# A change to a kernel

A Trainium2 kernel in Tile. Each change is traced through the code before it is run; then its result is given, and at the end why.

## The inputs

From the reference program:

~~~python
D_MODEL = 1024
BATCH = 1
SEQ = 512
DEPTH = 2
RET_HEADS = 8
RET_DK = 64
RET_DV = 128
RET_CHUNK = 128
RET_THETA = 10000.0
DSA_HEADS = 8
DSA_DIM = 64
ROT_DIM = DSA_DIM // 4
ROPE_THETA = 500000.0
IDX_HEADS = 4
IDX_DIM = 64
TOPK_MAX = 256
Q_BLOCK = 128
RWKV_HEADS = 8
RWKV_DIM = 64
DECAY_LORA = 64
AAA_LORA = 64
GATE_LORA = 128
RWKV_GN_EPS = 64e-5
D_FF = 2816
RMS_EPS = 1e-6
NEG_INF = -1e30
N_BRANCH = 3
RET_WIDTH = RET_HEADS * RET_DV
DSA_WIDTH = DSA_HEADS * DSA_DIM
RWKV_WIDTH = RWKV_HEADS * RWKV_DIM
RET_SIZES = (RET_HEADS * RET_DK, RET_HEADS * RET_DK, RET_HEADS * RET_DV, RET_HEADS * RET_DV)
DSA_SIZES = (DSA_HEADS * DSA_DIM, DSA_DIM, DSA_DIM, IDX_HEADS * IDX_DIM, IDX_DIM, IDX_HEADS)
RWKV_SIZES = (RWKV_WIDTH, RWKV_WIDTH, RWKV_WIDTH, DECAY_LORA, AAA_LORA, GATE_LORA)
GATE_COLS = N_BRANCH * D_MODEL
GROUP_SIZES = (sum(RET_SIZES), sum(DSA_SIZES), sum(RWKV_SIZES), GATE_COLS)
N_IN = sum(GROUP_SIZES)
_drawn_inputs = setup_inputs
def setup_inputs(seed: int = 0) -> dict:
    key = jax.random.key(seed)
    ks = iter(jax.random.split(key, 32))
    L, D = DEPTH, D_MODEL
    def normal(shape, scale):
        return jax.random.normal(next(ks), shape, jnp.float32) * scale
    def gain(shape):
        return 1.0 + normal(shape, 0.02)
    decay_base = jnp.tile(jnp.linspace(-6.0, 1.0, RWKV_DIM, dtype=jnp.float32), RWKV_HEADS)
    return {
        'x': normal((BATCH, SEQ, D), 1.0),
        'norm_ffa': gain((L, D)),
        'ffa_w_in': normal((L, D, 2 * D_FF), D ** -0.5),
        'ffa_w_out': normal((L, D_FF, D), D_FF ** -0.5),
        'norm_mix': gain((L, D)),
        'w_in': normal((L, D, N_IN), D ** -0.5),
        'rwkv_mu': jax.random.uniform(next(ks), (L, sum(RWKV_SIZES)), jnp.float32, 0.05, 0.95),
        'rwkv_w0': decay_base[None, :] + normal((L, RWKV_WIDTH), 0.1),
        'rwkv_w2': normal((L, DECAY_LORA, RWKV_WIDTH), 0.1 * DECAY_LORA ** -0.5),
        'rwkv_a0': normal((L, RWKV_WIDTH), 0.1),
        'rwkv_a2': normal((L, AAA_LORA, RWKV_WIDTH), 0.5 * AAA_LORA ** -0.5),
        'rwkv_g2': normal((L, GATE_LORA, RWKV_WIDTH), GATE_LORA ** -0.5),
        'rwkv_k_k': 0.85 + normal((L, RWKV_WIDTH), 0.02),
        'rwkv_k_a': 1.0 + normal((L, RWKV_WIDTH), 0.02),
        'rwkv_r_k': normal((L, RWKV_HEADS, RWKV_DIM), 0.1),
        'rwkv_ln_w': gain((L, RWKV_WIDTH)),
        'rwkv_ln_b': normal((L, RWKV_WIDTH), 0.02),
        'p_ret': normal((L, RET_WIDTH, D), RET_WIDTH ** -0.5),
        'p_dsa': normal((L, DSA_WIDTH, D), DSA_WIDTH ** -0.5),
        'p_rwkv': normal((L, RWKV_WIDTH, D), RWKV_WIDTH ** -0.5),
        'w_out': normal((L, D, D), D ** -0.5),
        'norm_ffb': gain((L, D)),
        'ffb_w_in': normal((L, D, 2 * D_FF), D ** -0.5),
        'ffb_w_out': normal((L, D_FF, D), D_FF ** -0.5),
        'norm_final': gain((D,)),
    }
def setup_inputs(seed=0):
    import zlib
    import numpy as np
    out = dict(_drawn_inputs(seed))
    spreads = {}
    factors = {'norm_ffa': 3.083,
     'rwkv_w2': 8.0,
     'rwkv_a0': 3.303,
     'rwkv_k_k': 23.832,
     'rwkv_k_a': 5.677,
     'rwkv_ln_w': 21.695,
     'rwkv_ln_b': 20.966,
     'norm_ffb': 4.545,
     'norm_final': 8.14}
    for name, (base, spread) in spreads.items():
        noise = np.random.default_rng([zlib.crc32(name.encode()), seed]).standard_normal(out[name].shape)
        drawn = base * np.exp(spread * noise) if base else spread * noise
        out[name] = __import__('jax').numpy.asarray(drawn.astype(out[name].dtype))
    for name, factor in factors.items():
        out[name] = (out[name] * factor).astype(out[name].dtype)
    return out
~~~

## The kernel

This version passes the check below. Parts that the changes do not touch are left out, as marked.

~~~python
from collections import deque
from contextlib import ExitStack, contextmanager
import concourse.bass as bass
import numpy as np
from concourse import mybir
P = 128
F32 = mybir.dt.float32
F32R = mybir.dt.float32r
I32 = mybir.dt.int32
BF16 = mybir.dt.bfloat16
AF = mybir.ActivationFunctionType
ALU = mybir.AluOpType
T = 512
D = 1024
KC = 8
DFF = 2816
NF = DFF // P
class Core:
    def __init__(self, tc, ctx):
        self.tc, self.nc, self.ctx = tc, tc.nc, ctx
        self.n = 0
        self.early = deque()
        self.level = {"rec": 0, "front": 100000, "split": 200000, "norm": 400000, "late": 800000}
        pool = lambda n, **kw: ctx.enter_context(tc.tile_pool(name=n, bufs=1, **kw))
        self.psp = pool("psp", space=bass.MemoryType.PSUM)
        self.cp = pool("cp")
        self.wp = pool("wp")
        self.xp = pool("xp")
        self.dp = pool("dp", space=bass.MemoryType.DRAM)
    def nm(self, s):
        self.n += 1
        return f"{s}_{self.n}"
    def ps(self, tag="f"):
        return self.psp.tile([P, T], F32, tag=tag, name=self.nm("ps" + tag), bufs={"d": 4, "r": 2, "f": 2}[tag])
    def dram(self, sh, tag, bufs=1):
        return self.dp.tile(sh, F32, tag=tag, name=self.nm(tag), bufs=bufs)
    def split(self, x, hi, lo):
        self.nc.scalar.activation(hi, x, AF.Copy)
        self.nc.vector.tensor_tensor(out=lo, in0=x, in1=hi.bitcast(F32), op=ALU.subtract)
    def load(self, src, n):
        raw = self.wp.tile([P, T], F32, tag="raw", name=self.nm("raw"), bufs=4)
        self.nc.sync.dma_start(raw[:, :n], src)
        return raw
    def wslot(self, src, n):
        raw = self.early.popleft() if self.early else self.load(src, n)
        hi = self.wp.tile([P, T], F32R, tag="whi", name=self.nm("whi"), bufs=3)
        lo = self.wp.tile([P, T], F32R, tag="wlo", name=self.nm("wlo"), bufs=3)
        with self.at("split"):
            self.split(raw[:, :n], hi[:, :n], lo[:, :n])
        return hi, lo
    @contextmanager
    def at(self, level):
        s, self.tc.cur_priority = self.tc.cur_priority, self.level[level]
        yield
        self.level[level], self.tc.cur_priority = self.tc.cur_priority, s
    def turn(self, out, x):
        return self.nc.tensor.transpose(out, x, self.ident)
    def run(self, gen):
        while True:
            try:
                next(gen)
            except StopIteration as e:
                return e.value
    def mm3(self, out, a, b, start, stop):
        nc = self.nc
        (ah, al), (bh, bl) = a, b
        nc.tensor.matmul(out, ah, bh, start=start, stop=False)
        yield
        nc.tensor.matmul(out, ah, bl, start=False, stop=False)
        yield
        nc.tensor.matmul(out, al, bh, start=False, stop=stop)
        yield
    def dense(self, w, x):
        yield True
        pt = self.ps("d")
        n = len(x)
        for s0 in range(0, n, 4):
            nk = min(4, n - s0)
            hi, lo = self.wslot(w[:, s0:s0 + nk, :].rearrange("p k f -> p (k f)"), nk * P)
            for k in range(nk):
                f = slice(k * P, k * P + P)
                yield from self.mm3(pt, (hi[:, f], lo[:, f]), x[s0 + k], s0 + k == 0, s0 + k == n - 1)
        return pt
    def dense_tok(self, w, n, evac):
        yield True
        pts = [self.ps("d") for _ in range(4)]
        for k in range(KC):
            hi, lo = self.wslot(w[:, k, :], n)
            xh, xl = self.xg[k]
            for t in range(4):
                f = slice(t * P, t * P + P)
                yield from self.mm3(pts[t][:, :n], (xh[:, f], xl[:, f]), (hi[:, :n], lo[:, :n]), k == 0, k == KC - 1)
        for t in range(4):
            evac(t, pts[t][:, :n])
    def rsqrt(self, x, sh, p, tag):
        nc = self.nc
        y = p.tile(sh, F32, tag=tag + "y", name=self.nm(tag), bufs=1)
        t = p.tile(sh, F32, tag=tag + "t", name=self.nm(tag), bufs=1)
        nc.vector.tensor_scalar(out=y.bitcast(I32), in0=x.bitcast(I32), scalar1=-0.5, scalar2=float(0x5F3759DF),
                                op0=ALU.mult, op1=ALU.add)
        for _ in range(3):
            nc.vector.tensor_tensor(out=t, in0=y, in1=y, op=ALU.mult)
            nc.vector.scalar_tensor_tensor(out=t, in0=t, scalar=-0.5, in1=x, op0=ALU.mult, op1=ALU.mult)
            nc.vector.scalar_tensor_tensor(out=y, in0=t, scalar=1.5, in1=y, op0=ALU.add, op1=ALU.mult)
        return y
    def prep(self, x, c, gi, p):
        nc = self.nc
        g = self.gains[:, gi, c:c + 1]
        hi = self.xp.tile([P, T], F32R, tag=f"xh{c}", name=self.nm("xh"))
        lo = self.xp.tile([P, T], F32R, tag=f"xl{c}", name=self.nm("xl"))
        nc.scalar.activation(hi, x, AF.Copy, scale=g)
        nc.vector.scalar_tensor_tensor(out=lo, in0=x, scalar=g, in1=hi.bitcast(F32), op0=ALU.mult, op1=ALU.subtract)
        if c == 0:
            self.xg = []
        self.xg.append((hi, lo))
        self.square(x, c, p)
    def square(self, x, c, p):
        nc = self.nc
        sq = p.tile([P, T], F32, tag="sq", name=self.nm("sq"), bufs=2)
        nc.scalar.activation(sq, x, AF.Square)
        if 0 < c < KC - 1:
            nc.gpsimd.tensor_tensor(out=sq, in0=sq, in1=self.ssq[0], op=ALU.add)
        self.ssq = [self.ssq[0], sq] if c == KC - 1 else [sq]
    def rstd(self, p, keep=True):
        nc = self.nc
        pt = self.ps()
        for i, sq in enumerate(self.ssq):
            for t in range(4):
                nc.tensor.matmul(pt[:, 4 * i + t:4 * i + t + 1], sq[:, t * P:(t + 1) * P], self.ones[:, :1], start=True, stop=True)
        ms = p.tile([P, 4], F32, tag="ms", name=self.nm("ms"))
        nc.vector.tensor_scalar(out=ms, in0=pt[:, :4], scalar1=1.0 / D, scalar2=1e-6, op0=ALU.mult, op1=ALU.add)
# ... lines 132 to 134 left out
        for t in range(4):
            self.turn(pb[:, t * P:t * P + P], self.rs[:, t:t + 1].to_broadcast([P, P]))
        if not keep:
            return pb
        self.rb = self.xp.tile([P, T], F32, tag="rb", name=self.nm("rb"))
        nc.scalar.activation(self.rb, pb, AF.Copy)
    def ffn(self, xT, w_in, w_out, out_cb, done):
        nc, tc = self.nc, self.tc
        with tc.tile_pool(name=self.nm("ffn"), bufs=1, reuse_waits="tile") as fp:
            tl = lambda tag, bufs=1, dt=F32: fp.tile([P, T], dt, tag=tag, name=self.nm(tag), bufs=bufs)
            act = []
            for j in range(NF):
                pg, pu = self.run(self.dense(w_in[j], self.xg)), self.run(self.dense(w_in[NF + j], self.xg))
                g, u, s = tl("g", 2), tl("u", 2), tl("s", 2)
                nc.vector.tensor_tensor(out=g, in0=pg, in1=self.rb, op=ALU.mult)
                nc.scalar.activation(s, g, AF.Tanh, scale=0.5)
                nc.vector.scalar_tensor_tensor(out=s, in0=s, scalar=1.0, in1=g, op0=ALU.add, op1=ALU.mult)
                nc.vector.tensor_tensor(out=u, in0=pu, in1=self.rb, op=ALU.mult)
                nc.gpsimd.tensor_tensor(out=u, in0=s, in1=u, op=ALU.mult)
                hi, lo = tl(f"ah{j}", dt=F32R), tl(f"al{j}", dt=F32R)
                self.split(u, hi, lo)
                act.append((hi, lo))
            for o in range(KC):
                pt = self.run(self.dense(w_out[o], act))
                nc.vector.scalar_tensor_tensor(out=xT[o], in0=pt, scalar=0.25, in1=xT[o], op0=ALU.mult, op1=ALU.add)
                out_cb(o, fp)
            done(fp)
C0 = float(np.exp(np.float64(-0.5)))
MU, W0, A0, KK, KA, RK, LNW, LNB, NPAR = 0, 14, 18, 22, 26, 30, 34, 38, 42
AHEAD, BEHIND = 18, 24
class Rwkv:
    def __init__(self, K, pool, par, w2a2, g2, cst, y_out):
        self.K, self.nc, self.tc, self.p = K, K.nc, K.tc, pool
        self.cst, self.y_out = cst, y_out
        self.gate, self.done = None, False
        nc = self.nc
        self.par = self.t("par", [P, NPAR])
        nc.sync.dma_start(self.par, par)
        raw = self.t("tha")
        nc.sync.dma_start(raw, w2a2)
        self.wa = self.stack(raw)
        self.g2 = self.t("g2")
        nc.sync.dma_start(self.g2, g2)
        self.bones = self.t("bones", [P, P], dt=F32R)
        nc.vector.tensor_copy(self.bones, cst["bones"])
        self.omm = self.t("omm", [P, 14])
        nc.vector.tensor_scalar(out=self.omm, in0=self.par[:, MU:MU + 14], scalar1=-1.0, scalar2=1.0, op0=ALU.mult, op1=ALU.add)
        self.hwa = self.t("hwa", [P, 8])
        nc.vector.tensor_scalar(out=self.hwa, in0=self.par[:, W0:W0 + 8], scalar1=0.5, scalar2=None, op0=ALU.mult)
        self.hka = self.t("hka", [P, 4])
        nc.vector.tensor_scalar(out=self.hka, in0=self.par[:, KA:KA + 4], scalar1=0.5, scalar2=None, op0=ALU.mult)
        self.oka = self.t("oka", [P, 4])
        nc.vector.tensor_scalar(out=self.oka, in0=self.hka, scalar1=-1.0, scalar2=1.0, op0=ALU.mult, op1=ALU.add)
        self.nkk = self.t("nkkc", [P, 4])
        nc.vector.tensor_scalar(out=self.nkk, in0=self.par[:, KK:KK + 4], scalar1=-1.0, scalar2=None, op0=ALU.mult)
    def t(self, tag, sh=(P, T), bufs=1, dt=F32):
        return self.p.tile(list(sh), dt, tag=tag, name=self.K.nm(tag), bufs=bufs)
    def stack(self, x):
        nc, r = self.nc, []
        for h in range(2):
            s, o = slice(64 * h, 64 * h + 64), slice(64 - 64 * h, 128 - 64 * h)
            y = self.t(f"stack{h}", dt=F32R)
            nc.scalar.activation(y[s], x[s], AF.Copy)
            nc.vector.tensor_tensor(out=y[o], in0=x[s], in1=y[s].bitcast(F32), op=ALU.subtract)
            r.append(y)
        return r
    def wide(self, h, ch):
        nc, s, z = self.nc, slice(64 * h, 64 * h + 64), self.K.ps("r")
        nc.tensor.matmul(z, self.wa[h][:, ch], self.lh[h], start=True, stop=False)
        nc.tensor.matmul(z, self.wa[h][s, ch], self.ll[s], start=False, stop=True)
        return z
    def shift(self, b, ps, out):
        nc = self.nc
        with self.K.at("rec"):
            pt = self.t("P", [P, T + 1], bufs=2)
            nc.gpsimd.memset(pt[:, 0:1], 0.0)
            nc.vector.tensor_tensor(out=pt[:, 1:], in0=ps, in1=self.K.rb, op=ALU.mult)
            nc.scalar.activation(out, pt[:, 1:], AF.Copy, scale=self.omm[:, b:b + 1])
            nc.vector.scalar_tensor_tensor(out=out, in0=pt[:, :T], scalar=self.par[:, MU + b:MU + b + 1], in1=out,
                                           op0=ALU.mult, op1=ALU.add)
    def lora(self, blk):
        nc = self.nc
        la, self.sg = self.t("bc"), self.t("sg")
        self.lh, self.ll = [self.t(f"lh{h}", dt=F32R) for h in range(2)], self.t("ll", dt=F32R)
        self.shift(12, (yield from blk(12)), la)
        self.shift(13, (yield from blk(13)), self.sg)
        with self.K.at("rec"):
            nc.scalar.activation(la[0:64, :], la[0:64, :], AF.Tanh)
            for h in range(2):
                s = slice(64 * h, 64 * h + 64)
                for o in (slice(0, 64), slice(64, 128)):
                    nc.scalar.activation(self.lh[h][o], la[s], AF.Copy)
                nc.vector.tensor_tensor(out=self.ll[s], in0=la[s], in1=self.lh[h][s].bitcast(F32), op=ALU.subtract)
            nc.scalar.activation(self.sg, self.sg, AF.Tanh, scale=0.5)
            nc.gpsimd.tensor_scalar(out=self.sg, in0=self.sg, scalar1=0.5, scalar2=0.5, op0=ALU.mult, op1=ALU.add)
    def front(self, p, blk):
        r, k, v = (self.t(n) for n in "rkv")
        for b, x in ((4 + p, k), (p, r), (8 + p, v)):
            self.shift(b, (yield from blk(b)), x)
        self.rkv = r, k, v
    def pairs(self, blk):
        K = self.K
        with K.at("front"):
            K.run(self.lora(blk))
            K.run(self.front(0, blk))
        self.blk = blk
        d = [None] * 5
        for s in range(5):
            streams = []
            if s < 4:
                streams.append([0.0, self.ahead(d, s), AHEAD])
            if s:
                streams.append([0.0, self.behind(d[s - 1]), BEHIND])
            while streams:
                e = min(streams, key=lambda x: x[0])
                try:
                    with K.at("rec"):
                        next(e[1])
                    e[0] += 1 / e[2]
                except StopIteration:
                    streams.remove(e)
        self.done = True
    def ahead(self, d, p):
        d[p] = self.front2(p, *self.rkv)
        yield
        yield from self.mid(d[p])
    def behind(self, d):
        yield from self.chain(d)
        self.post(d)
    def front2(self, p, r, k, v):
        nc, K, c = self.nc, self.K, self.cst
        par = self.par
        col = lambda a, i=p: a[:, i:i + 1]
        v3 = lambda a: a.rearrange("p (c t) -> p c t", c=8)
        ch = slice(p * P, (p + 1) * P)
        zw = self.wide(0, ch)
        cum = self.t("cum", [P, 8, 65])
# ... lines 272 to 276 left out
        E = self.t("E", [P, 8, 65])
# ... lines 278 to 318 left out
        bk = self.t("bk", [P, 8, P])
# ... lines 320 to 326 left out
        return dict(p=p, v=v, bv=bv, st=st, bk=bk, gch=gch)
    def mid(self, d):
        nc, K, c = self.nc, self.K, self.cst
        st, bk, v = d["st"], d["bk"], d["v"]
        zb = d["zb"] = self.t("zb", [P, 8, P], 2)
        for q in range(2):
            for h in range(2):
# ... lines 334 to 336 left out
                for i in range(4):
                    ck = 4 * q + i
                    zl = nc.tensor.matmul(z[:, i * P:(i + 1) * P], bk[s, ck, :], st[h][s, ck, :], start=True, stop=True)
                yield
                z3 = z.rearrange("p (i t) -> p i t", i=4)
# ... lines 342 to 344 left out
                nc.vector.tensor_tensor(out=st[h][o, cs, :], in0=z3[o], in1=mk[o], op=ALU.mult)
        with self.tc.issue_after(zl.ins):
            bt = d["bt"] = self.t("bkt", [P, 8, P], 2)
            for q in range(2):
                pt = K.ps("r")
                for i in range(4):
                    K.turn(pt[:, i * P:(i + 1) * P], bk[:, 4 * q + i, :])
                nc.scalar.activation(bt[:, 4 * q:4 * q + 4, :], pt.rearrange("p (c t) -> p c t", c=4), AF.Copy)
            sv = d["sv"] = [self.t("sv0", [P, 8, 64], 2), self.t("sv1", [P, 8, 64], 2)]
            pv = K.ps("r")
            for i in range(4):
                self.gate = K.turn(pv[:, i * P:(i + 1) * P], v[:, i * P:(i + 1) * P])
            pv4 = pv.rearrange("p (i h d) -> p i h d", i=4, h=2)
            for h in range(2):
                o = slice(64 - 64 * h, 128 - 64 * h)
                for par in range(2):
                    src = pv4[64 * par:64 * par + 64, :, h, :]
                    nc.scalar.activation(sv[h].rearrange("p (i e) d -> p i e d", e=2)[o, :, par, :], src, AF.Copy)
                nc.gpsimd.memset(sv[h][64 * h:64 * h + 64, 0, :], 0.0)
        if d["p"] < 3:
            with K.at("front"):
                K.run(self.front(d["p"] + 1, self.blk))
        yield
        dn = K.dram([4, 8, 32, 32], "dn", 2)
        N = self.t("N", [P, 32, 32])
        for h in range(2):
            for b in range(2):
                src = zb[64 * h + 32 * b:64 * h + 32 * b + 32, :, 64 * h + 32 * b:64 * h + 32 * b + 32]
                nc.sync.dma_start(dn[2 * h + b].rearrange("c s t -> s c t"), src)
        nc.sync.dma_start(N, dn.rearrange("b c s t -> (b c) s t")[None].to_broadcast([4, 32, 32, 32]))
        X = self.t("cum", [P, 8, 32])
        tmp = self.t("E", [P, 8 * 31])
        nc.sync.dma_start(X, c["idg"])
        for u in range(31):
            n, w = u // 4 + 1, 31 - u
            tv = tmp[:, :n * w].rearrange("p (s j) -> p s j", s=n)
            nc.gpsimd.tensor_tensor(out=tv, in0=X[:, 0:n, u:u + 1].to_broadcast([P, n, w]),
# ... lines 382 to 385 left out
        dx = K.dram([4, 8, 32, 32], "dx", 2)
        nc.sync.dma_start(dx.rearrange("b c (i g) t -> g (b c) i t", g=4), X)
        mt = d["mt"] = self.t("mt", [P, 8, 64], 2)
        m1 = self.t("m1", [P, 8, 32])
        for h in range(2):
            a = 64 * h
            for b in range(2):
                nc.sync.dma_start(mt[a + 32 * b:a + 32 * b + 32, :, 32 * b:32 * b + 32], dx[2 * h + b].rearrange("c s t -> s c t"))
            nc.vector.transpose(m1[a:a + 32].rearrange("p c t -> p (c t)"), mt[a:a + 32, :, 0:32])
            nc.gpsimd.memset(mt[a + 32:a + 64, :, 0:32], 0.0)
        pc = K.ps("r")
        cc = m1
        for h in range(2):
            a = 64 * h
            for ck in range(8):
                mm = nc.tensor.matmul(pc[a + 32:a + 64, ck * 32:ck * 32 + 32], zb[a:a + 32, ck, a + 32:a + 64], m1[a:a + 32, ck, :],
                                 start=True, stop=True)
            yield
            nc.scalar.activation(cc[a + 32:a + 64], pc[a + 32:a + 64, :256].rearrange("p (c t) -> p c t", c=8), AF.Copy)
# ... lines 405 to 409 left out
    def chain(self, d):
        nc, K = self.nc, self.K
        st, zb, mt, bt, sv, gch = (d[x] for x in ("st", "zb", "mt", "bt", "sv", "gch"))
        Y = d["Y"] = self.t("Y", [P, 8, 64])
        for ck in range(8):
# ... lines 415 to 418 left out
            X = self.t("cx", [P, P], bufs=2)
# ... lines 420 to 431 left out
            if ck < 7:
                B = self.t("cb", [P, 64], bufs=2)
# ... lines 434 to 448 left out
    def post(self, d):
        nc, K, p = self.nc, self.K, d["p"]
# ... lines 451 to 463 left out
        for q in range(2):
# ... lines 465 to 467 left out
            for h in range(2):
                s = slice(64 * h, 64 * h + 64)
                src = pt.rearrange("p (c t) -> p c t", c=4)[0:64, :, 64 - 64 * h:128 - 64 * h]
                nc.vector.tensor_scalar(out=y3[s, 4 * q:4 * q + 4, :], in0=src, scalar1=par[s, LNW + p:LNW + p + 1],
                                        scalar2=par[s, LNB + p:LNB + p + 1], op0=ALU.mult, op1=ALU.add)
        nc.gpsimd.tensor_tensor(out=y, in0=y, in1=d["bv"], op=ALU.add)
        pg = K.ps("r")
        with self.tc.issue_after(last.ins):
            nc.tensor.matmul(pg, self.g2[:, p * P:(p + 1) * P], self.sg, start=True, stop=True)
        nc.vector.tensor_tensor(out=y, in0=y, in1=pg, op=ALU.mult)
        self.y_out(p, y)
RG = [1.0 - 2.0 ** (-5.0 - h) for h in range(8)]
class Ret:
    def __init__(self, K, pool, cst, y_out):
        self.K, self.nc, self.tc, self.p, self.c, self.y_out = K, K.nc, K.tc, pool, cst, y_out
        self.gate = None
    def t(self, tag, sh=(P, T), bufs=1):
        return self.p.tile(list(sh), F32, tag=tag, name=self.K.nm(tag), bufs=bufs)
    def quarter(self, q, w):
        K, nc, c = self.K, self.nc, self.c
        X = [None] * 4
        kd = self.t("kd", [P, 4, P])
        self.dm, self.qdec = self.t("dm", [P, 2, P]), self.t("qdec", [P, P])
        nc.sync.dma_start(self.dm, c["dmask"][:, 2 * q:2 * q + 2, :])
        nc.sync.dma_start(self.qdec, c["qdec"][:, q, :])
        def evac(t, ps):
            x = X[t] = self.t("X", bufs=4)
            nc.scalar.activation(x, ps, AF.Copy, scale=K.rs[:, t:t + 1])
            x4 = x[:, 0:256].rearrange("p (h e d) -> p h e d", h=4, e=2)
            m = self.t("m", [P, 4, 2, 32])
            ss = c["rss"][:, t, :].rearrange("p (e d) -> p e d", e=2)
            for e in range(2):
                nc.gpsimd.tensor_tensor(out=m[:, :, e, :], in0=x4[:, :, 1 - e, :],
                                        in1=ss[:, e:e + 1, :].to_broadcast([P, 4, 32]), op=ALU.mult)
            x3 = x[:, 0:256].rearrange("p (h d) -> p h d", h=4)
            nc.vector.tensor_tensor(out=x3, in0=x3, in1=c["rcc"][:, t:t + 1, :].to_broadcast([P, 4, 64]), op=ALU.mult)
            nc.vector.tensor_tensor(out=x3, in0=x3, in1=m.rearrange("p h e d -> p h (e d)"), op=ALU.add)
            nc.gpsimd.tensor_tensor(out=kd[:, t, :].rearrange("p (h d) -> p h d", h=2), in0=x3[:, 2:4, :],
                                    in1=c["kdec"][:, 2 * q:2 * q + 2, None].to_broadcast([P, 2, 64]), op=ALU.mult)
        yield from K.dense_tok(w, 512, evac)
        with ExitStack() as es:
            if self.gate:
                es.enter_context(self.tc.issue_after(self.gate.ins))
            self.heads(q, X, kd)
    def heads(self, q, X, kd):
        K, nc, c = self.K, self.nc, self.c
        pk = K.ps()
        for j in range(3):
            for h in range(2):
                s = slice(64 * h, 64 * h + 64)
                kv = nc.tensor.matmul(pk[s, j * P:j * P + P], kd[:, j, s], X[j][:, 256 + P * h:384 + P * h], start=True, stop=True)
        S = self.t("S", [P, 3, P])
        nc.scalar.activation(S[:, 0, :], pk[:, 0:P], AF.Copy)
        for j in (1, 2):
            nc.vector.scalar_tensor_tensor(out=S[:, j, :], in0=S[:, j - 1, :], scalar=c["cdec"][:, q:q + 1],
                                           in1=pk[:, j * P:j * P + P], op0=ALU.mult, op1=ALU.add)
        qT, kT, qd = self.t("qT"), self.t("kT"), self.t("qd")
        for o, dst in ((0, qT), (P, kT)):
            pt = K.ps()
            for t in range(4):
                K.turn(pt[:, t * P:t * P + P], X[t][:, o:o + P])
            nc.scalar.activation(dst, pt, AF.Copy)
        nc.gpsimd.tensor_tensor(out=qd.rearrange("p (c i) -> p c i", c=4), in0=qT.rearrange("p (c i) -> p c i", c=4),
                                in1=self.qdec[:, None, :].to_broadcast([P, 4, P]), op=ALU.mult)
        sT = []
        for h in range(2):
            s = slice(64 * h, 64 * h + 64)
            pt = K.ps()
            for j in range(4):
                f = slice(j * P, j * P + P)
                last = nc.tensor.matmul(pt[:, f], kT[s, f], qT[s, f], start=True, stop=True)
            x = self.t("sT", bufs=2)
            nc.vector.tensor_tensor(out=x.rearrange("p (c i) -> p c i", c=4), in0=pt.rearrange("p (c i) -> p c i", c=4),
# ... lines 541 to 543 left out
        o = []
        with self.tc.issue_after(last.ins), self.tc.issue_after(kv.ins):
            for h in range(2):
                s = slice(64 * h, 64 * h + 64)
                pt = K.ps()
                for j in range(4):
                    f = slice(j * P, j * P + P)
                    nc.tensor.matmul(pt[:, f], sT[h][:, f], X[j][:, 256 + P * h:384 + P * h], start=True, stop=j == 0)
                    if j:
                        nc.tensor.matmul(pt[:, f], qd[s, f], S[s, j - 1, :], start=False, stop=True)
                x = self.t("o", bufs=2)
                nc.scalar.activation(x, pt, AF.Copy)
# ... lines 556 to 571 left out
class Dsa:
    def __init__(self, K, pool, cst, y_out):
        self.K, self.nc, self.tc, self.p, self.c, self.y_out = K, K.nc, K.tc, pool, cst, y_out
    def t(self, tag, sh=(P, T), bufs=1, dt=F32):
        return self.p.tile(list(sh), dt, tag=tag, name=self.K.nm(tag), bufs=bufs)
    def parts(self, pt, h, tag):
        nc = self.nc
        hi, lo = self.t(tag + "h", dt=F32R), self.t(tag + "l", dt=F32R)
        s = slice(64 * h, 64 * h + 64)
        for o in (slice(0, 64), slice(64, 128)):
            nc.scalar.activation(hi[o], pt[s], AF.Copy)
        for o in (slice(0, 64), slice(64, 128)):
            nc.vector.tensor_tensor(out=lo[o], in0=pt[s], in1=hi[s].bitcast(F32), op=ALU.subtract)
        return hi, lo
    def stack(self, pt):
        nc = self.nc
        r = []
        for h in range(2):
            s, o = slice(64 * h, 64 * h + 64), slice(64 - 64 * h, 128 - 64 * h)
            x = self.t("qs", bufs=4, dt=F32R)[:, :pt.shape[1]]
            nc.scalar.activation(x[s], pt[s], AF.Copy)
            nc.vector.tensor_tensor(out=x[o], in0=pt[s], in1=x[s].bitcast(F32), op=ALU.subtract)
            r.append(x)
        return r
    def dot(self, out, q, k, h):
        s, n = slice(64 * h, 64 * h + 64), out.shape[1]
        self.nc.tensor.matmul(out, q, k[0][:, :n], start=True, stop=False)
        return self.nc.tensor.matmul(out, q[s], k[1][s, :n], start=False, stop=True)
    def rope(self, x, nh, t):
        nc, c = self.nc, self.c
        m = self.t("rm", [P, 8, 16])
        for e in range(2):
            f, g = slice(8 * e, 8 * e + 8), slice(8 - 8 * e, 16 - 8 * e)
            nc.gpsimd.tensor_tensor(out=m[:, :nh, f], in0=x[:, :, g], in1=c["dss"][:, t:t + 1, f].to_broadcast([P, nh, 8]), op=ALU.mult)
        nc.gpsimd.tensor_tensor(out=x[:, :, 0:16], in0=x[:, :, 0:16], in1=c["dcc"][:, t:t + 1, :].to_broadcast([P, nh, 16]), op=ALU.mult)
        nc.gpsimd.tensor_tensor(out=x[:, :, 0:16], in0=x[:, :, 0:16], in1=m[:, :nh, :], op=ALU.add)
    def index(self, w):
        K, nc, c = self.K, self.nc, self.c
        X = [None] * 4
        self.v = self.t("v", [P, 4, P], dt=F32R)
        wh = self.t("wh", [P, 4, 4])
        def evac(t, ps):
            x = X[t] = self.t("X", bufs=6)
            nc.scalar.activation(x[:, :452], ps, AF.Copy, scale=K.rs[:, t:t + 1])
            self.rope(x[:, :384].rearrange("p (h d) -> p h d", h=6), 6, t)
            nc.gpsimd.tensor_copy(self.v[:, t, 0:64], x[:, 384:448])
            nc.gpsimd.tensor_tensor(out=self.v[:, t, 64:], in0=x[:, 384:448], in1=self.v[:, t, 0:64].bitcast(F32), op=ALU.subtract)
            nc.vector.tensor_scalar(out=wh[:, t, :], in0=x[:, 448:452], scalar1=0.0625, scalar2=None, op0=ALU.mult)
        yield from K.dense_tok(w, 452, evac)
        pt = K.ps()
        for t in range(4):
            K.turn(pt[:, t * P:t * P + P], X[t][:, 0:P])
        self.k = self.parts(pt, 0, "k")
        ki = self.parts(pt, 1, "ki")
        qi = []
        for b in range(2):
            pt = K.ps()
            for t in range(1, 4):
                K.turn(pt[:, t * P - P:t * P], X[t][:, P + b * P:2 * P + b * P])
            qi.append(self.stack(pt[:, :384]))
        self.B = [c["tri"]]
        with K.at("late"):
            for qt in range(1, 4):
                nk = (qt + 1) * P
                sc, B = self.t("sc"), self.t(f"B{qt}", [P, nk], dt=BF16)
                for h in range(4):
                    pr = K.ps()
                    self.last = self.dot(pr[:, :nk], qi[h // 2][h % 2][:, qt * P - P:qt * P], ki, h % 2)
                    r = self.t("L", bufs=2)
                    nc.scalar.activation(r[:, :nk], pr[:, :nk], AF.Relu)
                    wc = wh[:, qt, h:h + 1]
                    if h == 0:
                        nc.vector.tensor_scalar(out=sc[:, :nk], in0=r[:, :nk], scalar1=wc, scalar2=None, op0=ALU.mult)
                    else:
                        nc.vector.scalar_tensor_tensor(out=sc[:, :nk], in0=r[:, :nk], scalar=wc, in1=sc[:, :nk], op0=ALU.mult, op1=ALU.add)
                dgl = sc[:, qt * P:nk]
                nc.gpsimd.affine_select(out=dgl, in_=dgl, pattern=[[-1, P]], compare_op=ALU.is_ge, fill=-1e30, base=0,
                                        channel_multiplier=1)
                src, wk = sc, self.t("wk")
                for _ in range(16):
                    m8 = self.t("m8", [P, 8], 2)
                    nc.vector.max(out=m8, in_=src[:, :nk])
                    nc.vector.match_replace(out=wk[:, :nk], in_to_replace=m8, in_values=src[:, :nk], imm_value=-3e38)
                    src = wk
                nc.vector.tensor_scalar(out=B[:, :nk], in0=wk[:, :nk], scalar1=-2e38, scalar2=-1e30, op0=ALU.is_gt, op1=ALU.mult)
                self.B.append(B)
    def attend(self, w):
        K, nc = self.K, self.nc
        X = [None] * 4
        r8 = self.t("r8", [P, 4])
        nc.vector.tensor_scalar(out=r8, in0=K.rs, scalar1=0.125, scalar2=None, op0=ALU.mult)
        def evac(t, ps):
            x = X[t] = self.t("X", bufs=6)
            nc.scalar.activation(x, ps, AF.Copy, scale=r8[:, t:t + 1])
            self.rope(x.rearrange("p (h d) -> p h d", h=8), 8, t)
        yield from K.dense_tok(w, 512, evac)
        last = self.last
        for qt in range(4):
            nk = (qt + 1) * P
            pt = K.ps()
            with self.tc.issue_after(last.ins):
                for b in range(4):
                    K.turn(pt[:, b * P:b * P + P], X[qt][:, b * P:b * P + P])
            q = self.stack(pt)
            for b in range(4):
                L = [self.t("L", bufs=2) for _ in range(2)]
                for h in range(2):
                    pl, mx = K.ps(), self.t("mx", [P, 4], 4)
                    with self.tc.issue_after(last.ins):
                        self.dot(pl[:, :nk], q[h][:, b * P:b * P + P], self.k, h)
                    x = L[h][:, :nk]
                    nc.vector.tensor_tensor_reduce(out=x, in0=pl[:, :nk], in1=self.B[qt][:, :nk], scale=1.0, scalar=-3e38,
                                                   op0=ALU.add, op1=ALU.max, accum_out=mx[:, 0:1])
                    nc.vector.tensor_scalar(out=mx[:, 1:2], in0=mx[:, 0:1], scalar1=-1.0, scalar2=None, op0=ALU.mult)
                    nc.scalar.activation(x, x, AF.Exp, bias=mx[:, 1:2], accum_out=mx[:, 2:3])
                    nc.vector.reciprocal(mx[:, 3:4], mx[:, 2:3])
                    nc.gpsimd.tensor_scalar(out=x, in0=x, scalar1=mx[:, 3:4], scalar2=None, op0=ALU.mult)
                po = K.ps()
                for j in range(0, qt + 1, 2):
                    n = min(2, qt + 1 - j) * 2 * P
                    pt = K.ps()
                    for i in range(n // P):
                        c = (j + i // 2) * P
                        last = K.turn(pt[:, i * P:i * P + P], L[i % 2][:, c:c + P])
                    hi, lo = (self.t("X", bufs=6, dt=F32R)[:, :n] for _ in range(2))
                    K.split(pt[:, :n], hi, lo)
                    for i in range(n // (2 * P)):
                        f = slice(2 * P * i, 2 * P * i + 2 * P)
                        nc.tensor.matmul(po[:, :2 * P], self.v[:, j + i, :], hi[:, f], start=j + i == 0, stop=False)
                        nc.tensor.matmul(po[:, :2 * P], self.v[:, j + i, :], lo[:, f], start=False, stop=j + i == qt)
                x = self.t("ki" + "hl"[b % 2])
                y, z = x[:, :P], x[0:64, P:3 * P]
                nc.scalar.activation(z, po[64:128, :2 * P], AF.Copy)
                for h in range(2):
                    f = slice(h * P, h * P + P)
                    nc.vector.tensor_tensor(out=y[64 * h:64 * h + 64], in0=po[0:64, f], in1=z[:, f], op=ALU.add)
                self.y_out(qt, b, y)
CONSTS = ("ident", "ind2", "bones", "zmask", "rmask", "rcc", "rss", "dcc", "dss", "kdec", "cdec", "tri")
NTH = 24
NWARM = 8
def gate(K, w, tl):
    ps = yield from K.dense(w, K.xg)
    g, th = tl("g", 2), tl("th", 2)
    K.nc.vector.tensor_tensor(out=g, in0=ps, in1=K.rb, op=ALU.mult)
    K.nc.scalar.activation(th, g, AF.Tanh, scale=0.5)
    return g, th
def merge_gates(K, l, pool, a, thd):
    tl = lambda tag, bufs=1, dt=F32: pool.tile([P, T], dt, tag=tag, name=K.nm(tag), bufs=bufs)
    for j, d in enumerate(thd):
        _, th = yield from gate(K, a["wf"][l, 22 + j], tl)
        K.nc.sync.dma_start(d, th)
def ret_gates(K, l, pool, a, yret, yg):
    nc = K.nc
    tl = lambda tag, bufs=1, dt=F32: pool.tile([P, T], dt, tag=tag, name=K.nm(tag), bufs=bufs)
    for b in range(8):
        x = tl("y", 2)
        nc.sync.dma_start(x, yret[b])
        g, th = yield from gate(K, a["wf"][l, 14 + b], tl)
        nc.vector.scalar_tensor_tensor(out=g, in0=th, scalar=1.0, in1=g, op0=ALU.add, op1=ALU.mult)
        nc.vector.scalar_tensor_tensor(out=x, in0=g, scalar=0.5, in1=x, op0=ALU.mult, op1=ALU.mult)
        nc.sync.dma_start(yg[b], x)
def merge(K, l, pool, mh, a, yd, thd, rw):
    nc = K.nc
    tl = lambda tag, bufs=1, dt=F32: pool.tile([P, T], dt, tag=tag, name=K.nm(tag), bufs=bufs)
    mg = []
    for br, (nb, o, pw) in enumerate(((8, 0, "pret"), (4, 0, "pdsa"), (4, 4, "prw"))):
        while br == 2 and not rw.done:
            yield "wait"
        y = []
        for b in range(nb):
            x = tl("y", 2)
            nc.sync.dma_start(x, yd[br][b])
            hi, lo = tl(f"yh{o + b}", dt=F32R), tl(f"yl{o + b}", dt=F32R)
            K.split(x, hi, lo)
            y.append((hi, lo))
        for j in range(KC):
            i = 8 * br + j
            if i < len(thd):
                th = tl("th", 2)
                nc.sync.dma_start(th, thd[i])
            else:
                _, th = yield from gate(K, a["wf"][l, 22 + i], tl)
            pp = yield from K.dense(a[pw][l, j], y)
            if br == 0:
                m = tl(f"m{j}")
                mg.append(m)
                nc.vector.scalar_tensor_tensor(out=m, in0=th, scalar=1.0, in1=pp, op0=ALU.add, op1=ALU.mult)
            else:
                nc.vector.scalar_tensor_tensor(out=th, in0=th, scalar=1.0, in1=pp, op0=ALU.add, op1=ALU.mult)
                nc.gpsimd.tensor_tensor(out=mg[j], in0=mg[j], in1=th, op=ALU.add)
            if br == 2:
                K.split(mg[j], *mh(j))
def mixer(K, l, a, c, xd, xnew, out_cb, done):
    nc, tc = K.nc, K.tc
    yd = [[K.dram([P, T], f"y{br}_{b}") for b in range(nb)] for br, nb in enumerate((8, 4, 4))]
    yg = [K.dram([P, T], f"yg_{b}") for b in range(8)]
    thd = [K.dram([P, T], f"th_{b}") for b in range(NTH)]
    right = lambda n: tc.tile_pool(name=K.nm(n), bufs=1, side="right", reuse_waits="tile")
    def y_dsa(qt, b, y):
        nc.sync.dma_start(yd[1][b][:, qt * P:qt * P + P], y)
    blk = lambda b: K.dense(a["wf"][l, b], K.xg)
    rp = tc.alloc_tile_pool(name=K.nm("rw"), bufs=1, reuse_waits="tile")
    rw = Rwkv(K, rp, a["rpar"][l], a["w2a2"][l], a["g2"][l], dict(c, idg=a["idg"]), lambda p, y: nc.sync.dma_start(yd[2][p], y))
    def other():
        with right("dsa") as dp:
            ds = Dsa(K, dp, c, y_dsa)
            yield from ds.index(a["wd"][l])
            yield "index"
            with right("gp") as gp:
                yield from merge_gates(K, l, gp, a, thd)
            yield from ds.attend(a["wt"][l, 4])
        with right("ret") as tp:
            rt = Ret(K, tp, dict(c, dmask=a["dmask"], qdec=a["qdec"]), lambda h, y: nc.sync.dma_start(yd[0][h], y))
            for q in range(4):
                yield from rt.quarter(q, a["wt"][l, q])
        with right("gp") as gp:
            yield from ret_gates(K, l, gp, a, yd[0], yg)
        with right("mrg") as mp:
            yield from merge(K, l, mp, mh, a, (yg, yd[1], yd[2]), thd, rw)
    hp = None
    mhl = []
    def mh(j):
        nonlocal hp
        if hp is None:
            rp.release()
            hp = tc.alloc_tile_pool(name=K.nm("mh"), bufs=1, reuse_waits="tile")
        mhl.append(tuple(hp.tile([P, T], F32R, tag=f"{n}{j}", name=K.nm(n)) for n in ("mh", "ml")))
        return mhl[-1]
    work = other()
    with K.at("norm"):
        while next(work) != "wait":
            pass
    rw.pairs(blk)
    with K.at("norm"):
        K.run(work)
    x = xnew()
    for o in range(KC):
        nc.sync.dma_start(x[o], xd[o])
    with tc.tile_pool(name=K.nm("nrm"), bufs=1, reuse_waits="tile") as np_:
        for o in range(KC):
            pt = K.run(K.dense(a["wo"][l, o], mhl))
            nc.vector.scalar_tensor_tensor(out=x[o], in0=pt, scalar=0.5, in1=x[o], op0=ALU.mult, op1=ALU.add)
            out_cb(o, np_)
        done(np_)
    hp.release()
def hybrid(tc, a, out):
    nc = tc.nc
    with ExitStack() as ctx:
        K = Core(tc, ctx)
        tc.cur_priority = K.level["norm"]
        K.gains = K.cp.tile([P, 7, KC], F32, tag="gains", name="gains")
        nc.sync.dma_start(K.gains, a["gains"])
        K.ones = K.cp.tile([P, P], F32, tag="ones", name="ones")
        nc.vector.memset(K.ones, 1.0)
        xd = [K.dram([P, T], f"x{o}") for o in range(KC)]
        box = {}
        def xnew():
            box["p"] = tc.alloc_tile_pool(name=K.nm("x"), bufs=1, side="right", reuse_waits="tile")
            box["x"] = [box["p"].tile([P, T], F32, tag=f"x{o}", name=K.nm("x")) for o in range(KC)]
            return box["x"]
        x = xnew()
        c = {}
        def const(n):
            c[n] = K.cp.tile(list(a[n].shape), F32, tag=n, name=n)
            nc.sync.dma_start(c[n], a[n])
        with tc.tile_pool(name="in", bufs=1) as ip:
            warm, wps = ip.tile([P, P], F32, tag="warm", name="warm"), K.ps()
            nc.scalar.activation(warm, K.ones, AF.Copy)
            for _ in range(NWARM):
                nc.tensor.matmul(wps[:, :P], K.ones, warm, start=True, stop=True)
            for o in range(KC):
                nc.sync.dma_start(x[o], a["xT"][o * P:(o + 1) * P, :])
# ... lines 844 to 851 left out
            def after_a(o, p):
                nc.sync.dma_start(xd[o], x[o])
                K.prep(x[o], o, 3 * l + 1, p)
# ... lines 855 to 864 left out
                def fin(p):
                    rb = K.rstd(p, keep=False)
                    for o in range(KC):
                        nc.vector.scalar_tensor_tensor(out=x[o], in0=x[o], scalar=K.gains[:, 6, o:o + 1], in1=rb,
                                                       op0=ALU.mult, op1=ALU.mult)
                        nc.sync.dma_start(out[o * P:(o + 1) * P, :], x[o])
                K.ffn(x, a["ffb_in"][l], a["ffb_out"][l], lambda o, p: K.square(x[o], o, p), fin)
        box["p"].release()
def rope(seq, rot, theta):
    f=np.float32
    inv=(float(theta)**(-np.arange(0,rot,2)/rot)).astype(f)
    ang=np.arange(seq,dtype=f)[:,None]*inv[None,:]
    return np.cos(ang),np.sin(ang)
# ... lines 878 to 929 left out
def kernel(**inputs):
# ... lines 931 to 935 left out
    args = {n: nc.dram_tensor(f"in_{n}_dram", x.shape, mybir.dt.from_np(x.dtype), kind="ExternalInput").ap()
            for n, x in arrays.items()}
    out = nc.dram_tensor("out_0_dram", (D, T), F32, kind="ExternalOutput").ap()
# ... lines 939 to 943 left out
~~~

## The check

Each version is built for the chip and then run in the instruction-level simulator with its race detector on. The run must end, and the outputs must be finite and agree with the reference within bounds. A version can fail by a data race, a semaphore race, a deadlock, NaN or inf, wrong values, a read of memory that it has not written, or a refusal by the build. The simulator fills memory that was never written with NaN and refuses most reads of bytes that still belong to an earlier tile. Tile gives a tile its slot at its first write; tiles of one tag take their slots in the order in which the code first writes them, while other ready work may be reordered; a deadlock over slots is found when the kernel is built.

## Change 1, to the kernel above

~~~diff
--- before.py
+++ after.py
@@ -19,8 +19,8 @@
     def __init__(self, tc, ctx):
         self.tc, self.nc, self.ctx = tc, tc.nc, ctx
         self.n = 0
-        self.early = deque()
-        self.level = {"rec": 0, "front": 100000, "split": 200000, "norm": 400000, "late": 800000}
+        self.early, self.work = deque(), iter(())
+        self.level = {"rec": 0, "split": 200000, "norm": 400000, "late": 800000}
         pool = lambda n, **kw: ctx.enter_context(tc.tile_pool(name=n, bufs=1, **kw))
         self.psp = pool("psp", space=bass.MemoryType.PSUM)
         self.cp = pool("cp")
@@ -53,6 +53,17 @@
         s, self.tc.cur_priority = self.tc.cur_priority, self.level[level]
         yield
         self.level[level], self.tc.cur_priority = self.tc.cur_priority, s
+    def feed(self, n=None):
+        with self.at("norm"):
+            while n is None or n > 0:
+                try:
+                    new = next(self.work)
+                except StopIteration:
+                    return
+                if new == "wait":
+                    return
+                if n and not new:
+                    n -= 1
     def turn(self, out, x):
         return self.nc.tensor.transpose(out, x, self.ident)
     def run(self, gen):
@@ -162,6 +173,7 @@
 C0 = float(np.exp(np.float64(-0.5)))
 MU, W0, A0, KK, KA, RK, LNW, LNB, NPAR = 0, 14, 18, 22, 26, 30, 34, 38, 42
 AHEAD, BEHIND = 18, 24
+FEED = 250, 300, 300, 300, None
 class Rwkv:
     def __init__(self, K, pool, par, w2a2, g2, cst, y_out):
         self.K, self.nc, self.tc, self.p = K, K.nc, K.tc, pool
@@ -234,13 +246,14 @@
         self.rkv = r, k, v
     def pairs(self, blk):
         K = self.K
-        with K.at("front"):
+        with K.at("norm"):
             K.run(self.lora(blk))
             K.run(self.front(0, blk))
         self.blk = blk
         d = [None] * 5
         for s in range(5):
             streams = []
+            K.feed(FEED[s])
             if s < 4:
                 streams.append([0.0, self.ahead(d, s), AHEAD])
             if s:
@@ -362,11 +375,11 @@
                     nc.scalar.activation(sv[h].rearrange("p (i e) d -> p i e d", e=2)[o, :, par, :], src, AF.Copy)
                 nc.gpsimd.memset(sv[h][64 * h:64 * h + 64, 0, :], 0.0)
         if d["p"] < 3:
-            with K.at("front"):
+            with K.at("norm"):
                 K.run(self.front(d["p"] + 1, self.blk))
         yield
         dn = K.dram([4, 8, 32, 32], "dn", 2)
-        N = self.t("N", [P, 32, 32])
+        N = self.t("bk", [P, 8, P]).rearrange("p c t -> p (c t)").rearrange("p (s t) -> p s t", s=32)
         for h in range(2):
             for b in range(2):
                 src = zb[64 * h + 32 * b:64 * h + 32 * b + 32, :, 64 * h + 32 * b:64 * h + 32 * b + 32]
@@ -494,7 +507,7 @@
             x = X[t] = self.t("X", bufs=4)
             nc.scalar.activation(x, ps, AF.Copy, scale=K.rs[:, t:t + 1])
             x4 = x[:, 0:256].rearrange("p (h e d) -> p h e d", h=4, e=2)
-            m = self.t("m", [P, 4, 2, 32])
+            m = self.t("S", [P, 3 * P])[:, :256].rearrange("p (h e d) -> p h e d", h=4, e=2)
             ss = c["rss"][:, t, :].rearrange("p (e d) -> p e d", e=2)
             for e in range(2):
                 nc.gpsimd.tensor_tensor(out=m[:, :, e, :], in0=x4[:, :, 1 - e, :],
@@ -516,7 +529,7 @@
             for h in range(2):
                 s = slice(64 * h, 64 * h + 64)
                 kv = nc.tensor.matmul(pk[s, j * P:j * P + P], kd[:, j, s], X[j][:, 256 + P * h:384 + P * h], start=True, stop=True)
-        S = self.t("S", [P, 3, P])
+        S = self.t("S", [P, 3 * P]).rearrange("p (j v) -> p j v", j=3)
         nc.scalar.activation(S[:, 0, :], pk[:, 0:P], AF.Copy)
         for j in (1, 2):
             nc.vector.scalar_tensor_tensor(out=S[:, j, :], in0=S[:, j - 1, :], scalar=c["cdec"][:, q:q + 1],
@@ -633,7 +646,7 @@
         with K.at("late"):
             for qt in range(1, 4):
                 nk = (qt + 1) * P
-                sc, B = self.t("sc"), self.t(f"B{qt}", [P, nk], dt=BF16)
+                sc, B = self.t("X", bufs=6), self.t(f"B{qt}", [P, nk], dt=BF16)
                 for h in range(4):
                     pr = K.ps()
                     self.last = self.dot(pr[:, :nk], qi[h // 2][h % 2][:, qt * P - P:qt * P], ki, h % 2)
@@ -647,7 +660,7 @@
                 dgl = sc[:, qt * P:nk]
                 nc.gpsimd.affine_select(out=dgl, in_=dgl, pattern=[[-1, P]], compare_op=ALU.is_ge, fill=-1e30, base=0,
                                         channel_multiplier=1)
-                src, wk = sc, self.t("wk")
+                src, wk = sc, self.t("X", bufs=6)
                 for _ in range(16):
                     m8 = self.t("m8", [P, 8], 2)
                     nc.vector.max(out=m8, in_=src[:, :nk])
@@ -715,12 +728,7 @@
     K.nc.vector.tensor_tensor(out=g, in0=ps, in1=K.rb, op=ALU.mult)
     K.nc.scalar.activation(th, g, AF.Tanh, scale=0.5)
     return g, th
-def merge_gates(K, l, pool, a, thd):
-    tl = lambda tag, bufs=1, dt=F32: pool.tile([P, T], dt, tag=tag, name=K.nm(tag), bufs=bufs)
-    for j, d in enumerate(thd):
-        _, th = yield from gate(K, a["wf"][l, 22 + j], tl)
-        K.nc.sync.dma_start(d, th)
-def ret_gates(K, l, pool, a, yret, yg):
+def gates(K, l, pool, a, yret, yg, thd):
     nc = K.nc
     tl = lambda tag, bufs=1, dt=F32: pool.tile([P, T], dt, tag=tag, name=K.nm(tag), bufs=bufs)
     for b in range(8):
@@ -730,6 +738,9 @@
         nc.vector.scalar_tensor_tensor(out=g, in0=th, scalar=1.0, in1=g, op0=ALU.add, op1=ALU.mult)
         nc.vector.scalar_tensor_tensor(out=x, in0=g, scalar=0.5, in1=x, op0=ALU.mult, op1=ALU.mult)
         nc.sync.dma_start(yg[b], x)
+    for j, d in enumerate(thd):
+        _, th = yield from gate(K, a["wf"][l, 22 + j], tl)
+        nc.sync.dma_start(d, th)
 def merge(K, l, pool, mh, a, yd, thd, rw):
     nc = K.nc
     tl = lambda tag, bufs=1, dt=F32: pool.tile([P, T], dt, tag=tag, name=K.nm(tag), bufs=bufs)
@@ -775,17 +786,15 @@
     def other():
         with right("dsa") as dp:
             ds = Dsa(K, dp, c, y_dsa)
-            yield from ds.index(a["wd"][l])
-            yield "index"
+            with right("ret") as tp:
+                rt = Ret(K, tp, dict(c, dmask=a["dmask"], qdec=a["qdec"]), lambda h, y: nc.sync.dma_start(yd[0][h], y))
+                yield from ds.index(a["wd"][l])
+                yield "index"
+                for q in range(4):
+                    yield from rt.quarter(q, a["wt"][l, q])
+            yield from ds.attend(a["wt"][l, 4])
             with right("gp") as gp:
-                yield from merge_gates(K, l, gp, a, thd)
-            yield from ds.attend(a["wt"][l, 4])
-        with right("ret") as tp:
-            rt = Ret(K, tp, dict(c, dmask=a["dmask"], qdec=a["qdec"]), lambda h, y: nc.sync.dma_start(yd[0][h], y))
-            for q in range(4):
-                yield from rt.quarter(q, a["wt"][l, q])
-        with right("gp") as gp:
-            yield from ret_gates(K, l, gp, a, yd[0], yg)
+                yield from gates(K, l, gp, a, yd[0], yg, thd)
         with right("mrg") as mp:
             yield from merge(K, l, mp, mh, a, (yg, yd[1], yd[2]), thd, rw)
     hp = None
@@ -797,13 +806,12 @@
             hp = tc.alloc_tile_pool(name=K.nm("mh"), bufs=1, reuse_waits="tile")
         mhl.append(tuple(hp.tile([P, T], F32R, tag=f"{n}{j}", name=K.nm(n)) for n in ("mh", "ml")))
         return mhl[-1]
-    work = other()
+    K.work = other()
     with K.at("norm"):
-        while next(work) != "wait":
+        while next(K.work) != "index":
             pass
     rw.pairs(blk)
-    with K.at("norm"):
-        K.run(work)
+    K.feed()
     x = xnew()
     for o in range(KC):
         nc.sync.dma_start(x[o], xd[o])
~~~

### Trace

1. The diff, in order.
- `Core.__init__`: adds `self.work` and drops the level "front".
- `feed(n)`: new. It advances `self.work` at level "norm" and counts down `n` on each falsy yield.
- `FEED = 250, 300, 300, 300, None`.
- `pairs`: the first `lora` and `front(0)` move to "norm", and `K.feed(FEED[s])` runs before each stage's streams.
- `mid`: the next `front` moves to "norm", and `N` becomes a view of a new tile of tag `bk`.
- `Ret`: `m` becomes a view of tag `S` (384 floats per partition), and `S` is the same size reshaped.
- `Dsa.index`: `sc` and `wk` move to tag `X`, bufs 6.
- `merge_gates` and `ret_gates` become one `gates`.
- `other()`: the `ret` pool nests in `dsa`, the order is index, quarters, attend, gates, merge, and only index runs before `pairs`.
- Tail: `K.feed()` replaces `K.run(work)`.

2. The names. Printed users of level "front" were `pairs` and `mid`, and both now name "norm". `feed` restores the priority through the `finally`-less but normally exiting `at`. No printed generator yields inside an `at` block of its own: the "late" block of `index` and the "split" block of `wslot` hold no yield. The priority bookkeeping holds.

3. `N` on tag `bk`. The `bk` tile is [P, 8, 128], 1024 floats, and `p (s t)` with s=32 gives [P, 32, 32], the old shape. The printed readers of the old `bk` are the matmuls into `z` and `K.turn(..., bk[:, 4 * q + i, :])`. Both precede the DMA that writes `N` in code, and none of them waits on `N`. The slot can therefore pass on. Closed by the position of those turns before `dn = K.dram`.

4. `m` on tag `S`. The slice [:, :256] with h=4, e=2 leaves d=32, so the shape is [P, 4, 2, 32]. Each `m` is consumed by the vector add in the same `evac`, before the next `m` or `S` is written. The old `S` is read last by `qd[s, f], S[s, j - 1, :]` in the preceding quarter. No later tile is needed to release it.

5. `sc` and `wk` on `X`. The four index tiles take four of six slots. qt=1 takes the other two. For qt=2 and qt=3, the slots come from X[0..3], whose last readers are the turns before the late block. Tiles 11 to 14 belong to `attend` and wait on finished score work. `hi` and `lo` there need two more slots, and four plus two is six, as before. This closes.

6. What does one `next(self.work)` leave open? `dense_tok` begins with `yield True`, then allocates `pts = [self.ps("d") for _ in range(4)]`. Each `mm3` yields None three times. One call yields 8 * 4 * 3 = 96 Nones and releases its four tiles only at `evac`, after the last. `ps` gives tag "d" exactly 4 buffers.

7. Where does `K.feed(250)` stop? The work stands just after "index". Quarter 0 consumes 96 counts and quarter 1 reaches 192; `heads` does not yield. The remaining 58 fall in quarter 2. k=0 to 3 use 48; k=4 then gives t=0, 1, 2 nine counts and t=3 one. `n` becomes 0 and `while n is None or n > 0` ends at once. The True boundary is used only to avoid a decrement; nothing runs on to it. The generator is suspended with all four "d" tiles written and unfinished, and with the k=4 `whi`/`wlo` pair still owed two matmuls.

8. What is emitted next? Stage 0 starts `self.ahead(d, 0)`. `front2` is partly left out, but its printed lines use "r" for `wide`. Then `mid` reaches `if d["p"] < 3` with p=0 and calls `K.run(self.front(1, self.blk))`. That runs three `K.dense` calls to completion: `pt = self.ps("d")` each, and `wslot` at s0=0 and s0=4, so six `whi` and six `wlo` tiles. The generator of quarter 2 resumes only at `K.feed(FEED[1])`, after the whole of stage 0.

9. Can the scheduler's reordering clear this? The first "d" tile of `front(1)` is first written by its first matmul and needs a slot. All four belong to quarter 2's `pts`. Each is freed after its `evac`, which needs k=5, 6 and 7. Those need three more `whi`/`wlo` pairs, which in code order stand after the six pairs of `front(1)`.

10. Tags `whi` and `wlo` have 3 buffers. The two owed matmuls of k=4 can be issued early, since their operands and PSUM tiles exist, so all three pairs can become free. The next three tiles in tag order are pairs 1, 2 and 3 of `front(1)`. Pairs 1 and 2 are released only by matmuls into the first front "d" tile, and pair 3 by matmuls into the second. None can be written while quarter 2 holds the four slots. Pair 4 cannot be written, and so neither can the k=5 pair, which is seventh.

11. The cycle is: front matmul → "d" slot → `evac` of quarter 2 → matmuls of k=5 → `whi` slot → front matmul. Would priority break it? Both sides are at "norm", and priority does not change the first-write order within a tag. Nor would spare PSUM banks: "d" 4, "r" 2 and "f" 2 make 8, and the Trainium skill's PSUM page gives 8 banks of 2 KiB per partition, each [P, 512] F32 tile filling one.

12. Did the earlier arrangement meet this? There `while next(work) != "wait"` ran all work to the `yield "wait"` in `merge`, which stands before any `dense` of branch 2, and `pairs` then ran with no open accumulation. The count disagreement with `FEED` is thus real and new: 250 is not a multiple of 96.

13. Remaining places. With `FEED[4]` None, feed runs to "wait", since `rw.done` is False, and after `pairs` the loop proceeds. The right-hand pools open and close as a stack. `gates` reads `yret` after all quarters wrote it and fills `thd` before `merge`. The space sum of `dsa`, `ret` and `rw` together cannot be formed, because many tiles of `front2`, `chain` and `post` are left out.

14. Weighing. The retagged tiles and the new order of the work close. The suspension inside `dense_tok` does not: it holds every "d" slot while later-coded `dense` calls take every weight slot ahead of the tiles that would finish it. This holds for every schedule that keeps the first-write order within a tag. The forecast is a slot deadlock found when the kernel is built; an unseen space overrun is the smaller alternative.

Verdict before the run: it deadlocks (chance of passing: 6 in 100).

### Result

The version deadlocked.

~~~text
DeadlockException: Deadlock detected!
Tile P_1099_4738 (needed by I-4739, InstMemset from kernel.py::222) is waiting for a slot of tag 'P' of pool 'rw_698' (bufs=2); all of that tag's slots are held by P_1083_4654, P_1091_4696.
Tile uv0_1565_6700 (needed by I-6702, InstTensorCopy from kernel.py::437) is waiting for a slot of tag 'uv0' of pool 'rw_698' (bufs=2); all of that tag's slots are held by uv0_1517_6468, uv0_1526_6512.
Tile uv1_1566_6701 (needed by I-6703, InstTensorCopy from kernel.py::437) is waiting for a slot of tag 'uv1' of pool 'rw_698' (bufs=2); all of that tag's slots are held by uv1_1518_6469, uv1_1527_6513.
Tile cum_1570_6724 (needed by I-6726, InstDMACopy from kernel.py::390) is waiting for a slot of tag 'cum' of pool 'rw_698' (bufs=1); all of that tag's slots are held by cum_1493_6396.
Tile psd_1076_4617 (needed by I-4624, InstMatmult from kernel.py::78) is waiting for a slot of tag 'd' of pool 'psp' (bufs=4); all of that tag's slots are held by psd_1019_4391, psd_1020_4392, psd_1021_4393, psd_1022_4394.
Tile qdec_1151_5053 (needed by I-5055, InstDMACopy from kernel.py::505) is waiting for a slot of tag 'qdec' of pool 'ret_711' (bufs=1); all of that tag's slots are held by qdec_1018_4388.
Tile whi_1089_4680 (needed by I-4682, InstActivation from kernel.py::38) is waiting for a slot of tag 'whi' of pool 'wp' (bufs=3); all of that tag's slots are held by whi_1078_4620, whi_1081_4638, whi_1086_4662.
Tile raw_1111_4884 (needed by I-4885, InstDMACopy from kernel.py::42) is waiting for a slot of tag 'raw' of pool 'wp' (bufs=4); all of that tag's slots are held by raw_1088_4678, raw_1093_4702, raw_1096_4720, raw_1108_4866.
Tile dm_1150_5052 (needed by I-5054, InstDMACopy from kernel.py::504) is waiting for a slot of tag 'dm' of pool 'ret_711' (bufs=1); all of that tag's slots are held by dm_1017_4387.
If the tiles on a line above must be live at the same time, raise bufs= for their tag or give some of them another tag.
[cut]
~~~

## Trying a fix

Trace steps 7 to 11 found this fault. `psd_1019` to `psd_1022` are the open `pts` of a suspended quarter; `psd_1076` and `whi_1089` are the later-coded `front` waits. A repair must end `feed` only at a `yield True`, before `pts` exists.

~~~diff
--- before.py
+++ after.py
@@ -56,10 +56,10 @@
     def feed(self, n=None):
         with self.at("norm"):
-            while n is None or n > 0:
+            while True:
                 try:
                     new = next(self.work)
                 except StopIteration:
                     return
-                if new == "wait":
+                if new == "wait" or n == 0 and new:
                     return
                 if n and not new:
~~~

After 250 counts the feed finishes quarter 2 at 288 and stops at quarter 3's `yield True`, with no "d" tile open; later stops also fall between dense calls. Each slot's earlier users then precede its next tile in code. The feeds run past their counts, which shifts work between stages only. The main risk left is the space total of `dsa`, `ret` and `rw`, or a fault in left-out lines. Chance of passing: 77 in 100.

The patched version passed the check.

The run confirms that stopping at `yield True` builds and passes; the patched version was not run on a chip. It cures the fault and gives up only the exact `FEED` counts: stage 0 takes 288. "A repair must end `feed` only at a `yield True`" is too narrow, since `feed` also ends at "wait" and on `StopIteration`. The forecast's doubt about the space total and left-out lines did not come true in this check.

## Why change 1 failed

The deciding rule is that tiles of one tag are first written in code order. It is stated under "The check", and the message's full tags agree with it. Before the change, `work` ran to "wait" before `pairs`, so each `dense_tok` call had been traced through its `evac` before any `front`. With the patch no stop leaves a `dense_tok` call between its first `pts` tile and its `evac`, and this cures the fault.

On a chip. The build stops while the instructions are being ordered, so no program exists and nothing reaches a chip.

The trace in hindsight. The forecast before the run was right, and by the real cause. Step 7 decided it by running 250 down to the middle of k=4, and steps 9 to 11 closed the cycle; the message bears them out.

Part of `front2` in step 8 is left out, but the printed `mid` call suffices for the cycle. Step 13 left the space sum open. The patched version keeps the same tags and pools and passes, which settles that doubt for this check and agrees with steps 3 to 5 on `bk`, `S` and `X`. No second fault showed.

To carry over. When a change suspends a generator on a yield count and then runs other code that uses the same slot tags, run the count down through the yields of each call and check that it cannot stop between the allocation of accumulators and their evacuation. If it can, compare the slots left, and the weight tiles coded before it resumes, with each tag's bufs.
